# A change to a kernel

A Trainium2 kernel in Tile for eight cores. Each change is traced through the code before it is run; then its result is given, and at the end why.

## The inputs

From the reference program:

~~~python
D_MODEL = 1024
BATCH = 1
SEQ = 2048
DEPTH = 1
D_RNN = D_MODEL
RNN_BLOCKS = 16
RNN_BLOCK = D_RNN // RNN_BLOCKS
CONV_WIDTH = 4
LRU_C = 8.0
N_HEADS = 8
HEAD_DIM = D_MODEL // (2 * N_HEADS)
V_DIM = 2 * HEAD_DIM
D_QK = N_HEADS * 2 * HEAD_DIM
D_ATTN = N_HEADS * V_DIM
Q_BLOCK = 128
SPLIT_SIZES = (D_RNN, D_RNN, D_QK, D_QK, D_ATTN, D_ATTN, 2 * D_MODEL)
D_IN_TOTAL = sum(SPLIT_SIZES)
NORM_EPS = 1e-6
kernel_name = "hawk_diffattn_gated_parallel_block"
_first_inputs = setup_float32
_narrow_inputs = setup_float32
~~~

The reference program's inputs, by name, type and shape, before any split over the cores:

~~~text
x: bfloat16 [1, 2048, 1024]
pre_g: bfloat16 [1, 1024]
post_g: bfloat16 [1, 1024]
w_in: bfloat16 [1, 1024, 8192]
conv_w: bfloat16 [1, 4, 1024]
conv_b: bfloat16 [1, 1024]
lru_wa: bfloat16 [1, 16, 64, 64]
lru_ba: bfloat16 [1, 16, 64]
lru_wx: bfloat16 [1, 16, 64, 64]
lru_bx: bfloat16 [1, 16, 64]
lru_a: bfloat16 [1, 1024]
attn_lq1: bfloat16 [1, 64]
attn_lk1: bfloat16 [1, 64]
attn_lq2: bfloat16 [1, 64]
attn_lk2: bfloat16 [1, 64]
subln_g: bfloat16 [1, 128]
w_br_rnn: bfloat16 [1, 1024, 1024]
w_br_attn: bfloat16 [1, 1024, 1024]
w_out: bfloat16 [1, 1024, 1024]
~~~

## The kernel

This version passes the check below.

~~~python
import concourse.bass as bass
import concourse.tile as tile
from concourse import mybir
from concourse.kernels.custom_comms.mesh import tile_mesh_alltoall_device
from concourse.replica_groups import get_cc_xor_peer_info
ALL = ("core_a", "core_b", "hbm")
F32 = mybir.dt.float32
BF = mybir.dt.bfloat16
ACT = mybir.ActivationFunctionType
ALU = mybir.AluOpType
AX = mybir.AxisListType
GROUPS = [list(range(8))]
EPS = 1e-6
LAM_INIT = 0.2
BOUND = 64.0
THR = (BOUND * 8.0) ** 2
def input_shard_spec():
    return {
        "conv_w": (None, None, ALL),
        "conv_b": (None, ALL),
        "lru_wa": (None, ALL, None, None),
        "lru_wx": (None, ALL, None, None),
        "lru_ba": (None, ALL, None),
        "lru_bx": (None, ALL, None),
        "lru_a": (None, ALL),
    }
def kernel(tc, ins, outs):
    nc = tc.nc
    out = outs[0]
    pid = nc.sync.partition_id()
    V, S, G, T = nc.vector, nc.scalar, nc.gpsimd, nc.tensor
    from contextlib import ExitStack
    with ExitStack() as st:
        cst = st.enter_context(tc.tile_pool(name="cst", bufs=1))
        big = st.enter_context(tc.tile_pool(name="big", bufs=1))
        ov = st.enter_context(tc.tile_pool(name="ov", bufs=1))
        wk = st.enter_context(tc.tile_pool(name="wk", bufs=2))
        sm = st.enter_context(tc.tile_pool(name="sm", bufs=4))
        pp = st.enter_context(tc.tile_pool(name="pp", bufs=2, space=bass.MemoryType.PSUM))
        ps_s = st.enter_context(tc.tile_pool(name="pss", bufs=2, space=bass.MemoryType.PSUM))
        ps_o = st.enter_context(tc.tile_pool(name="pso", bufs=2, space=bass.MemoryType.PSUM))
        ET = mybir.EngineType
        man = ExitStack()
        man.enter_context(tc.manual_schedule(engines={ET.PE, ET.SP, ET.Pool}))
        ug = [[ov.tile([128, 8, 4, 128], BF, name=f"ug{p}{h}", offset=p * 16384 + h * 8192) for h in range(2)] for p in range(2)]
        wgm = ov.tile([128, 8, 2048], BF, name="wgm", offset=32768)
        wA = ov.tile([128, 8, 6, 128], BF, name="wA", offset=81920)
        xo = big.tile([128, 2, 1024], BF, name="xo")
        for p in range(2):
            nc.sync.dma_start(out=xo[:, p, :], in_=ins["x"][0, bass.ds(pid * 128 + p * 1024, 128), :])
        wv = ins["w_in"].rearrange("o (t p) f -> p (o t) f", p=128)
        def load_wA(part):
            return nc.sync.dma_start(out=wA[:, :, part, :], in_=wv[:, :, bass.ds(pid * 128 + part * 1024, 128)])
        def load_wgm(c):
            c0, c1 = c
            return nc.sync.dma_start(out=wgm[:, :, c0:c1], in_=wv[:, :, 6144 + c0:6144 + c1])
        load_wgm((0, 256))
        load_wA(2)
        load_wA(3)
        prm = cst.tile([32, 128], BF, name="prm")
        V.memset(prm[:], 0.0)
        S.dma_start(out=prm[0:8, :], in_=ins["pre_g"][0].rearrange("(t p) -> t p", p=128))
        S.dma_start(out=prm[8:12, :], in_=ins["conv_w"][0])
        S.dma_start(out=prm[12:13, :], in_=ins["conv_b"][:, :])
        S.dma_start(out=prm[13:14, :], in_=ins["lru_ba"][0].rearrange("g j -> (g j)").unsqueeze(0))
        G.dma_start(out=prm[14:15, :], in_=ins["lru_bx"][0].rearrange("g j -> (g j)").unsqueeze(0))
        G.dma_start(out=prm[15:16, :], in_=ins["lru_a"][:, :])
        G.dma_start(out=prm[16:17, :], in_=ins["subln_g"][:, :])
        ident = cst.tile([128, 128], BF, name="ident")
        G.memset(ident[:], 1.0)
        G.affine_select(out=ident[:], in_=ident[:], pattern=[[-1, 128]], compare_op=ALU.is_equal, fill=0.0, base=0, channel_multiplier=1)
        mhalf = cst.tile([128, 8], F32, name="mhalf")
        G.memset(mhalf[:], -0.5)
        def rsqrt(dst, src, n):
            G.tensor_tensor(dst, src, mhalf[:, 0:n], ALU.pow)
        qz = big.tile([128, 2, 2048], BF, name="qz")
        kz = big.tile([128, 2, 2048], BF, name="kz")
        lo, hi = slice(0, 64), slice(64, 128)
        V.memset(kz[hi, 0, :], 0.0)
        V.memset(kz[lo, 1, :], 0.0)
        uo = big.tile([128, 2, 8, 128], BF, name="uo")
        prmf = cst.tile([128, 32], F32, name="prmf")
        uns = []
        for p in range(2):
            sq = wk.tile([128, 1024], BF, tag="sq", name="sq", bufs=1)
            ss = sm.tile([128, 1], F32, tag="ss", name="ss")
            S.activation(sq[:], xo[:, p, :], ACT.Square, accum_out=ss[:])
            ms = sm.tile([128, 1], F32, tag="ms", name="ms")
            V.tensor_scalar(ms[:], ss[:], 1.0 / 1024, EPS, ALU.mult, ALU.add)
            rs = sm.tile([128, 1], F32, tag="rs", name="rs")
            rsqrt(rs[:], ms[:], 1)
            un = wk.tile([128, 1024], BF, tag="un", name="un")
            V.tensor_scalar(un[:], xo[:, p, :], rs[:], None, ALU.mult)
            uns.append(un)
        late = []
        with tc.collective(replica_groups=GROUPS, shared_outs=[ug[p][h][:] for p in range(2) for h in range(2)], sems=4, stream="u") as cc:
            incs = []
            for p in range(2):
                for h in range(2):
                    pt = ps_s.tile([128, 4, 128], BF, tag="s", name="pt")
                    for t in range(4):
                        T.transpose(pt[:, t, :], uns[p][:, (h * 4 + t) * 128:(h * 4 + t + 1) * 128], ident[:])
                    if p == 0 and h == 0:
                        ppr = pp.tile([128, 32], BF, tag="p", name="ppr")
                        T.transpose(ppr[:], prm[:], ident[0:32, 0:32])
                        V.tensor_copy(prmf[:], ppr[:])
                    V.tensor_tensor(uo[:, p, h * 4:h * 4 + 4, :], pt[:], prmf[:, h * 4:h * 4 + 4].unsqueeze(2).to_broadcast([128, 4, 128]), ALU.mult)
                    k = p * 2 + h
                    incs.append(cc.remote_dma_broadcast_einops(
                        ug[p][h][:].rearrange("p r t k -> p r (t k)"), uo[:, p, h * 4:h * 4 + 4, :].rearrange("p t k -> p (t k)"),
                        remote_sem=cc.sems[k], repeat="R p f -> S p R f"))
            trig = cc.last_trigger.ins.name
            for k in range(4):
                cc.wait_inc(cc.sems[k], incs[k], acquire=[ug[k // 2][k % 2][:]])
        for f, arg in ((load_wA, 4), (load_wA, 5), (load_wA, 0), (load_wA, 1), (load_wgm, (256, 1024)), (load_wgm, (1024, 2048))):
            ld = f(arg)
            if not late:
                tc.add_manual_dep(ld.ins, trig, mybir.DependencyInfo(mybir.DependencyClass.Sync, mybir.DependencyReason.DATA), reason="loads after the sends")
            late.append(ld)
        wg = cst.tile([128, 2, 128], BF, name="wg")
        V.memset(wg[:], 0.0)
        for i, n in enumerate(("lru_wa", "lru_wx")):
            for g in range(2):
                nc.sync.dma_start(out=wg[g * 64:(g + 1) * 64, i, g * 64:(g + 1) * 64], in_=ins[n][0, g])
        lam_in = cst.tile([128, 4, 64], BF, name="lam_in")
        for i, n in enumerate(("attn_lq1", "attn_lk1", "attn_lq2", "attn_lk2")):
            nc.sync.dma_start(out=lam_in[:, i, :], in_=ins[n][0, :].partition_broadcast(128))
        post_b = cst.tile([128, 1024], BF, name="post_b")
        nc.sync.dma_start(out=post_b[:], in_=ins["post_g"][0, :].partition_broadcast(128))
        G.memset(qz[hi, 0, :], 0.0)
        G.memset(qz[lo, 1, :], 0.0)
        bones = cst.tile([128, 128], BF, name="bones")
        G.memset(bones[:], 0.0)
        G.memset(bones[0:64, 0:64], 1.0)
        G.memset(bones[64:128, 64:128], 1.0)
        onec = cst.tile([128, 1], BF, name="onec")
        G.memset(onec[:], 1.0)
        xr = big.tile([128, 3 + 2048], BF, name="xr")
        G.memset(xr[:, 0:3], 0.0)
        va = big.tile([128, 16, 129], BF, name="va")
        G.memset(va[:, :, 128:129], 1.0)
        for r in (64, 96):
            G.memset(kz[r:r + 1, 0, :], 1.0)
            G.memset(kz[r - 64:r - 63, 1, :], 1.0)
        hb = cst.tile([128, 2], F32, name="hb")
        V.tensor_scalar(hb[:], prmf[:, 13:15], 0.5, None, ALU.mult)
        cwf = prmf[:, 8:12]
        ab = cst.tile([128, 4], F32, name="ab")
        S.activation(ab[:, 0:1], prmf[:, 15:16], ACT.Abs)
        S.activation(ab[:, 0:1], ab[:, 0:1], ACT.Exp, scale=-1.0)
        S.activation(ab[:, 0:1], ab[:, 0:1], ACT.Ln, bias=1.0)
        V.tensor_scalar(ab[:, 1:2], prmf[:, 15:16], -1.0, 0.0, ALU.mult, ALU.max)
        V.tensor_tensor(ab[:, 2:3], ab[:, 0:1], ab[:, 1:2], ALU.add)
        sp4 = cst.tile([128, 2], F32, name="sp4")
        V.tensor_scalar(sp4[:, 0:1], ab[:, 2:3], 4.0, None, ALU.mult)
        V.tensor_scalar(sp4[:, 1:2], ab[:, 2:3], -4.0, None, ALU.mult)
        subf = cst.tile([128, 1], F32, name="subf")
        V.tensor_scalar(subf[:], prmf[:, 16:17], (1.0 - LAM_INIT) * 0.5, None, ALU.mult)
        gt = big.tile([128, 2, 8, 256], BF, name="gt")
        def gm_unit(u):
            ps = pp.tile([128, 2, 256], F32, tag="p", name="ps")
            for j in range(2):
                col = (u * 2 + j) * 128
                for t in range(8):
                    T.matmul(ps[:, j, :], wgm[:, t, col:col + 128], uo[:, :, t, :], start=t == 0, stop=t == 7)
                if j == 0:
                    yield
            tg = wk.tile([128, 2, 256], BF, tag="tg", name="tg", bufs=1)
            S.activation(tg[:], ps[:], ACT.Tanh, scale=0.5)
            d = (u % 4) * 2
            V.tensor_scalar(gt[:, u // 4, d:d + 2, :], tg[:], 0.5, 0.5, ALU.mult, ALU.add)
            yield
        for _ in gm_unit(0):
            pass
        def mm(ps, part, c, ts):
            for t in ts:
                T.matmul(ps, wA[:, t, part, :], ug[c // 2][t // 4][:, (c % 2) * 4:(c % 2) * 4 + 4, t % 4, :], start=t == 0, stop=t == 7)
        nmx = cst.tile([128, 2, 4], F32, name="nmx")
        def qk_mm(tiles, p, h):
            for cc_ in range(2):
                for n in range(2):
                    mm(tiles[cc_][:, n, :], 2 + n, p * 2 + cc_, range(h * 4, h * 4 + 4))
        def qk_evac(tiles, p):
            res = []
            for cc_ in range(2):
                c = p * 2 + cc_
                tk = slice(c * 512, (c + 1) * 512)
                for n, z in ((0, qz), (1, kz)):
                    ps = tiles[cc_][:, n, :]
                    V.tensor_copy(z[lo, 0, tk], ps[lo, :])
                    if n == 0:
                        V.tensor_copy(z[hi, 1, tk], ps[hi, :])
                    else:
                        S.copy(z[hi, 1, tk], ps[hi, :])
                    sqn = wk.tile([128, 512], BF, tag="sqn", name="sqn", bufs=4)
                    S.activation(sqn[:], ps, ACT.Square)
                    res.append((n, c, sqn))
            return res
        def qk_norm(res):
            for n, c, sqn in res:
                pn = ps_o.tile([128, 512], F32, tag="o", name="pn")
                T.matmul(pn[:], bones[:], sqn[:], start=True, stop=True)
                V.reduce_max(nmx[:, n, c:c + 1], pn[:], axis=AX.X)
        t0 = [ps_s.tile([128, 2, 512], F32, tag="s", name="pqk") for _ in range(2)]
        qk_mm(t0, 0, 0)
        qk_mm(t0, 0, 1)
        r0 = qk_evac(t0, 0)
        t1 = [ps_s.tile([128, 2, 512], F32, tag="s", name="pqk") for _ in range(2)]
        qk_mm(t1, 1, 0)
        qk_norm(r0)
        qk_mm(t1, 1, 1)
        r1 = qk_evac(t1, 1)
        sza = big.tile([128, 16, 128], BF, name="sza")
        def vza(u):
            ps = pp.tile([128, 2, 256], F32, tag="p", name="ps")
            for j in range(2):
                ti = u * 2 + j
                for t in range(8):
                    T.matmul(ps[:, j, :], ug[ti // 8][t // 4][:, ti % 8, t % 4, :], wA[:, t, 4:6, :], start=t == 0, stop=t == 7)
            ti = u * 2
            V.tensor_copy(va[:, ti:ti + 2, 0:128], ps[:, :, 0:128])
            tz = wk.tile([128, 2, 128], F32, tag="tz", name="tz")
            S.activation(tz[:], ps[:, :, 128:256], ACT.Tanh, scale=0.5)
            V.scalar_tensor_tensor(sza[:, ti:ti + 2, :], tz[:], 1.0, ps[:, :, 128:256], ALU.add, ALU.mult)
        yrs = big.tile([128, 8, 2, 128], BF, name="yrs")
        a = ov.tile([128, 2048], F32, name="a", offset=65536)
        m2 = ov.tile([128, 2048], F32, name="m2", offset=73728)
        bb = ov.tile([128, 2048], F32, name="bb", offset=94208)
        for u in range(3):
            vza(u)
        qk_norm(r1)
        nm2 = cst.tile([128, 4], F32, name="nm2")
        V.tensor_reduce(nm2[:, 0:2], nmx[:], AX.X, ALU.max)
        V.tensor_tensor(nm2[:, 2:3], nm2[:, 0:1], nm2[:, 1:2], ALU.mult)
        okb = cst.tile([128, 1], BF, name="okb")
        V.tensor_scalar(okb[:], nm2[:, 2:3], THR, None, ALU.is_le)
        for u in range(3, 6):
            vza(u)
        pk = ps_o.tile([1, 1], F32, tag="o", name="pk")
        T.matmul(pk[:], okb[:], onec[:], start=True, stop=True)
        oki = cst.tile([1, 1], mybir.dt.int32, name="oki")
        V.tensor_copy(oki[:], pk[:])
        for u in range(6, 8):
            vza(u)
        lam_t = cst.tile([128, 64], F32, name="lam_t")
        lam_s = cst.tile([128, 4], F32, name="lam_s")
        for i in range(2):
            V.scalar_tensor_tensor(lam_t[:], lam_in[:, 2 * i, :], 1.0, lam_in[:, 2 * i + 1, :], ALU.mult, ALU.mult, accum_out=lam_s[:, i:i + 1])
        S.activation(lam_s[:, 0:2], lam_s[:, 0:2], ACT.Exp)
        V.tensor_tensor(lam_s[:, 2:3], lam_s[:, 0:1], lam_s[:, 1:2], ALU.subtract)
        lam = cst.tile([128, 1], F32, name="lam")
        V.tensor_scalar(lam[:], lam_s[:, 2:3], LAM_INIT, None, ALU.add)
        man.close()
        nok = nc.values_load(oki[0:1, 0:1], min_val=0, max_val=128)
        with tc.If(nok < 128, preferred_fallthrough_block=False):
            nmz = big.tile([128, 2, 128], BF, name="nmz")
            V.memset(nmz[:], 0.0)
            for i in range(16):
                qs = slice(i * 128, (i + 1) * 128)
                nk = (i + 1) * 128
                nch = (nk + 511) // 512
                mx = sm.tile([128, 2, 4], F32, tag="mx", name="mx")
                for c in range(2):
                    for ch in range(nch):
                        w = min(512, nk - ch * 512)
                        ps = pp.tile([128, 512], F32, tag="p", name="ps")
                        last = ch == nch - 1
                        T.matmul(ps[:, 0:w], qz[:, c, qs], kz[:, c, ch * 512:ch * 512 + w], start=True, stop=True)
                        if last:
                            dm = wk.tile([128, 128], F32, tag="dm", name="dm")
                            V.tensor_copy(dm[:], ps[:, w - 128:w])
                            G.affine_select(out=dm[:], in_=dm[:], pattern=[[-1, 128]], compare_op=ALU.is_ge, fill=-3e38, base=0, channel_multiplier=1)
                            V.reduce_max(mx[:, c, ch:ch + 1], dm[:], axis=AX.X)
                            if w > 128:
                                m1 = sm.tile([128, 1], F32, tag="m1", name="m1")
                                V.reduce_max(m1[:], ps[:, 0:w - 128], axis=AX.X)
                                V.tensor_tensor(mx[:, c, ch:ch + 1], mx[:, c, ch:ch + 1], m1[:], ALU.max)
                        else:
                            V.reduce_max(mx[:, c, ch:ch + 1], ps[:], axis=AX.X)
                nf = sm.tile([128, 2], F32, tag="nf", name="nf")
                V.tensor_reduce(nf[:], mx[:, :, 0:nch], AX.X, ALU.max, negate=True)
                for c in range(2):
                    r = 64 - 64 * c
                    V.tensor_copy(nmz[:, c, r:r + 1], nf[:, c:c + 1])
                    V.tensor_tensor(nmz[:, c, r + 32:r + 33], nf[:, c:c + 1], nmz[:, c, r:r + 1], ALU.subtract)
                    pm = ps_o.tile([128, 128], BF, tag="o", name="pm")
                    T.transpose(pm[:], nmz[:, c, :], ident[:])
                    for rr in (r, r + 32):
                        V.tensor_copy(qz[rr:rr + 1, c, qs], pm[rr:rr + 1, :])
        man2 = ExitStack()
        man2.enter_context(tc.manual_schedule(engines={ET.PE, ET.SP}))
        W = {}
        def xr_proj(c):
            ps = pp.tile([128, 512], F32, tag="p", name="ps")
            mm(ps[:], 0, c, range(4))
            yield
            mm(ps[:], 0, c, range(4, 8))
            V.tensor_copy(xr[:, 3 + c * 512:3 + (c + 1) * 512], ps[:])
            xc = wk.tile([128, 512], F32, tag="xc", name="xc", bufs=1)
            V.tensor_scalar(xc[:], xr[:, c * 512:c * 512 + 512], cwf[:, 0:1], prmf[:, 12:13], ALU.mult, ALU.add)
            for k in range(1, 3):
                V.scalar_tensor_tensor(xc[:], xr[:, c * 512 + k:c * 512 + k + 512], cwf[:, k:k + 1], xc[:], ALU.mult, ALU.add)
            xb = W[f"xb{c}"] = wk.tile([128, 512], BF, tag="xb", name="xb")
            V.scalar_tensor_tensor(xb[:], xr[:, c * 512 + 3:c * 512 + 515], cwf[:, 3:4], xc[:], ALU.mult, ALU.add)
            yield
        def lru(c):
            xb = W[f"xb{c}"]
            tk = slice(c * 512, (c + 1) * 512)
            pr = pp.tile([128, 512], F32, tag="p", name="pr")
            T.matmul(pr[:], wg[:, 0, :], xb[:], start=True, stop=True)
            tr = wk.tile([128, 512], F32, tag="tr", name="tr")
            S.activation(tr[:], pr[:], ACT.Tanh, bias=hb[:, 0:1], scale=0.5)
            pi = pp.tile([128, 512], F32, tag="p", name="pi")
            T.matmul(pi[:], wg[:, 1, :], xb[:], start=True, stop=True)
            ti_ = wk.tile([128, 512], F32, tag="ti", name="ti_", bufs=1)
            S.activation(ti_[:], pi[:], ACT.Tanh, bias=hb[:, 1:2], scale=0.5)
            S.activation(a[:, tk], tr[:], ACT.Exp, bias=sp4[:, 1:2], scale=sp4[:, 1:2])
            th = wk.tile([128, 512], F32, tag="th", name="th", bufs=1)
            S.activation(th[:], tr[:], ACT.Tanh, bias=sp4[:, 0:1], scale=sp4[:, 0:1])
            V.tensor_tensor(tr[:], a[:, tk], a[:, tk], ALU.mult)
            V.scalar_tensor_tensor(m2[:, tk], tr[:], 1.0, th[:], ALU.add, ALU.mult)
            V.scalar_tensor_tensor(bb[:, tk], ti_[:], 1.0, xb[:], ALU.add, ALU.mult)
        def scan(c):
            tk = slice(c * 512, (c + 1) * 512)
            if c == 0:
                S.activation(m2[:], m2[:], ACT.Sqrt)
            V.scalar_tensor_tensor(bb[:, tk], bb[:, tk], 0.5, m2[:, tk], ALU.mult, ALU.mult)
            h = m2
            V.tensor_tensor_scan(h[:, tk], a[:, tk], bb[:, tk], 0.0 if c == 0 else h[:, c * 512 - 1:c * 512], ALU.mult, ALU.add)
        def zr_proj(c):
            tk = slice(c * 512, (c + 1) * 512)
            ps = pp.tile([128, 512], F32, tag="p", name="ps")
            mm(ps[:], 1, c, range(4))
            yield
            mm(ps[:], 1, c, range(4, 8))
            tz2 = wk.tile([128, 512], F32, tag="tz2", name="tz2", bufs=1)
            S.activation(tz2[:], ps[:], ACT.Tanh, scale=0.5)
            V.scalar_tensor_tensor(tz2[:], tz2[:], 1.0, ps[:], ALU.add, ALU.mult)
            s0 = (c % 2) * 4
            V.scalar_tensor_tensor(
                yrs[:, s0:s0 + 4, c // 2, :], m2[:, tk].rearrange("p (s k) -> p s k", s=4), 0.5,
                tz2[:].rearrange("p (s k) -> p s k", s=4), ALU.mult, ALU.mult)
            yield
        def rnn():
            yield from xr_proj(0)
            yield from xr_proj(1)
            lru(0)
            yield from xr_proj(2)
            lru(1)
            yield from xr_proj(3)
            lru(2)
            lru_last = zr_proj(0)
            next(lru_last)
            lru(3)
            for c in range(4):
                scan(c)
            next(lru_last)
            yield
            for c in range(1, 4):
                yield from zr_proj(c)
            W["yrv"] = ov.tile([128, 8, 2, 128], BF, name="yrv", offset=90112)
            tile_mesh_alltoall_device(
                tc, W["yrv"][:].rearrange("p r a k -> p r (a k)"), yrs[:].rearrange("p r a k -> p r (a k)"), replica_groups=GROUPS, stream="r")
            for n, o, src in (("wbr", 0, "w_br_rnn"), ("wba", 16384, "w_br_attn"), ("wo", 65536, "w_out")):
                W[n] = ov.tile([128, 8, 1024], BF, name=n, offset=o)
                nc.sync.dma_start(out=W[n][:], in_=ins[src].rearrange("o (t p) f -> p (o t) f", p=128))
        def gms():
            for u in range(1, 8):
                yield from gm_unit(u)
        def br_r(p):
            if p == 0:
                W["trg"] = ov.tile([128, 2, 8, 128], BF, name="trg", offset=81920)
            pk_ = slice(p * 128, (p + 1) * 128)
            for d4 in range(2):
                ps = pp.tile([128, 4, 128], F32, tag="p", name="ps")
                for j in range(4):
                    dt = d4 * 4 + j
                    for e in range(8):
                        T.matmul(ps[:, j, :], W["wbr"][:, e, dt * 128:(dt + 1) * 128], W["yrv"][:, e, p, :], start=e == 0, stop=e == 7)
                    if j == 1:
                        yield
                V.tensor_tensor(W["trg"][:, p, d4 * 4:d4 * 4 + 4, :], ps[:], gt[:, 0, d4 * 4:d4 * 4 + 4, pk_], ALU.mult)
                yield
        yas = [big.tile([128, 8, 128], BF, name=f"yas{p}") for p in range(2)]
        yav = [big.tile([128, 8, 128], BF, name=f"yav{p}") for p in range(2)]
        def tail(p):
            pk_ = slice(p * 128, (p + 1) * 128)
            mT = ov.tile([128, 8, 128], BF, name=f"mT{p}", offset=86016 + p * 2048)
            for d4 in range(2):
                ps = pp.tile([128, 4, 128], F32, tag="p", name="ps")
                for j in range(4):
                    dt = d4 * 4 + j
                    for e in range(8):
                        T.matmul(ps[:, j, :], W["wba"][:, e, dt * 128:(dt + 1) * 128], yav[p][:, e, :], start=e == 0, stop=e == 7)
                    if j == 1:
                        yield
                tm = wk.tile([128, 4, 128], F32, tag="tm", name="tm", bufs=1)
                V.tensor_tensor(tm[:], ps[:], gt[:, 1, d4 * 4:d4 * 4 + 4, pk_], ALU.mult)
                V.tensor_tensor(mT[:, d4 * 4:d4 * 4 + 4, :], tm[:], W["trg"][:, p, d4 * 4:d4 * 4 + 4, :], ALU.add)
                yield
            yy = wk.tile([128, 2, 512], F32, tag="yy", name="yy", bufs=1)
            s2 = sm.tile([128, 2], F32, tag="s2", name="s2")
            ysq = wk.tile([128, 512], BF, tag="sq", name="ysq", bufs=1)
            for n in range(2):
                ps = pp.tile([128, 512], F32, tag="p", name="ps")
                for dt in range(8):
                    T.matmul(ps[:], mT[:, dt, :], W["wo"][:, dt, n * 512:(n + 1) * 512], start=dt == 0, stop=dt == 7)
                    if dt == 3:
                        yield
                S.activation(ysq[:], ps[:], ACT.Square, accum_out=s2[:, n:n + 1])
                V.scalar_tensor_tensor(yy[:, n, :], ps[:], 32.0, post_b[:, n * 512:(n + 1) * 512], ALU.mult, ALU.mult)
                if n == 0:
                    yield
            ms = sm.tile([128, 1], F32, tag="ms", name="ms")
            V.tensor_scalar(ms[:], s2[:, 1:2], s2[:, 0:1], 1024.0 * EPS, ALU.add, ALU.add)
            rs = sm.tile([128, 1], F32, tag="rs", name="rs")
            rsqrt(rs[:], ms[:], 1)
            ot = wk.tile([128, 1024], BF, tag="un", name="ot")
            for n in range(2):
                cs = slice(n * 512, (n + 1) * 512)
                V.scalar_tensor_tensor(ot[:, cs], yy[:, n, :], rs[:], xo[:, p, cs], ALU.mult, ALU.add)
            og = ov.tile([128, 8, 1024], BF, name=f"og{p}", offset=32768 + p * 16384)
            with tc.collective(replica_groups=GROUPS, shared_outs=[og[:]], sems=2, stream=f"o{p}") as cc:
                for arm in tc.SwitchCoreId([ET.Pool], n=256):
                    me = arm.logical % 8
                    to = get_cc_xor_peer_info(arm.logical, me, node_id_4=arm.node_id_4)
                    for n in range(2):
                        cs = slice(n * 512, (n + 1) * 512)
                        cc.remote_dma(og[:, me, cs], ot[:, cs], remote_sem=cc.sems[n], pid=to.peer_pid,
                                      routing_id=to.peer_routing_id, dma_engine_mask=to.peer_dma_mask)
                    if me == 0:
                        inc = sum(
                            bin(get_cc_xor_peer_info(arm.logical ^ r, r, node_id_4=arm.node_id_4).peer_dma_mask).count("1")
                            for r in range(8))
                        for n in range(2):
                            cc.wait_inc(cc.sems[n], inc, acquire=[og[:, :, n * 512:(n + 1) * 512]])
            with tc.If(pid == 0, preferred_fallthrough_block=True):
                for n in range(2):
                    cs = slice(n * 512, (n + 1) * 512)
                    nc.sync.dma_start(
                        out=out[0, p * 1024:(p + 1) * 1024, cs].rearrange("(r k) f -> k r f", r=8), in_=og[:, :, cs]
                    )
            yield
        batches = [(i, j0, min(4, i + 1 - j0)) for i in range(16) for j0 in range(0, i + 1, 4)]
        pts, pos = {}, {}
        def emit_S(b):
            i, j0, n = batches[b]
            qs = slice(i * 128, (i + 1) * 128)
            ps = ps_s.tile([128, 4, 2, 128], F32, tag="s", name="ps")
            for jj in range(n):
                j = j0 + jj
                for c in range(2):
                    T.matmul(ps[:, jj, c, :], kz[:, c, j * 128:(j + 1) * 128], qz[:, c, qs], start=True, stop=True)
            pt = wk.tile([128, 4, 2, 128], BF, tag="pt", name="pt", bufs=3)
            S.activation(pt[:, 0:n], ps[:, 0:n], ACT.Exp, scale=0.125)
            if j0 + n == i + 1:
                G.affine_select(out=pt[:, n - 1], in_=pt[:, n - 1], pattern=[[0, 2], [1, 128]], compare_op=ALU.is_ge, fill=0.0, base=0, channel_multiplier=-1)
            pts[b] = pt
        def emit_AV(b):
            i, j0, n = batches[b]
            if j0 == 0:
                pos[i] = ps_o.tile([128, 2, 256], F32, tag="o", name="po")
            po, pt = pos[i], pts.pop(b)
            for jj in range(n):
                j = j0 + jj
                for c in range(2):
                    T.matmul(po[:, c, 0:129], pt[:, jj, c, :], va[:, j, :], start=j == 0 and c == 0, stop=j == i, skip_group_check=True)
            if j0 + n < i + 1:
                return None
            ri = sm.tile([128, 2], F32, tag="ri", name="ri")
            V.reciprocal(ri[:], po[:, :, 128])
            l2 = sm.tile([128, 1], F32, tag="l2", name="l2")
            V.tensor_tensor(l2[:], ri[:, 1:2], lam[:], ALU.mult)
            t2 = wk.tile([128, 128], F32, tag="t2", name="t2")
            V.tensor_scalar(t2[:], po[:, 1, 0:128], l2[:], None, ALU.mult)
            o = wk.tile([128, 128], F32, tag="o", name="o")
            V.scalar_tensor_tensor(o[:], po[:, 0, 0:128], ri[:, 0:1], t2[:], ALU.mult, ALU.subtract)
            osq = wk.tile([128, 128], F32, tag="osq", name="osq")
            ss = sm.tile([128, 1], F32, tag="ss", name="ss")
            V.scalar_tensor_tensor(osq[:], o[:], 1.0, o[:], ALU.mult, ALU.mult, accum_out=ss[:])
            ms = sm.tile([128, 1], F32, tag="ms", name="ms")
            V.tensor_scalar(ms[:], ss[:], 1.0 / 128, EPS, ALU.mult, ALU.add)
            rs = sm.tile([128, 1], F32, tag="rs", name="rs")
            rsqrt(rs[:], ms[:], 1)
            ya = wk.tile([128, 128], BF, tag="ya", name="ya", bufs=3)
            V.scalar_tensor_tensor(ya[:], o[:], rs[:], sza[:, i, :], ALU.mult, ALU.mult)
            return ya
        def emit_T(i, ya):
            pm = pp.tile([128, 128], BF, tag="p", name="pm")
            T.transpose(pm[:], ya[:], ident[:])
            V.tensor_scalar(yas[i // 8][:, i % 8, :], pm[:], subf[:], None, ALU.mult)
            if i % 8 == 7:
                tile_mesh_alltoall_device(tc, yav[i // 8][:], yas[i // 8][:], replica_groups=GROUPS, stream=f"a{i // 8}")
        def chain():
            yield from rnn()
            yield from gms()
            yield from br_r(0)
            yield from tail(0)
        fill = chain()
        pend = []
        emit_S(0)
        for b in range(len(batches)):
            if b + 1 < len(batches):
                emit_S(b + 1)
            next(fill, None)
            ya = emit_AV(b)
            pend = [(d - 1, i, y) for d, i, y in pend]
            while pend and pend[0][0] <= 0:
                emit_T(*pend.pop(0)[1:])
            if ya is not None:
                pend.append((2, batches[b][0], ya))
        held = br_r(1)
        next(held)
        next(held)
        for _, i, y in pend:
            emit_T(i, y)
        for _ in fill:
            pass
        for _ in held:
            pass
        for _ in tail(1):
            pass
        man2.close()
~~~

## The check

Each version is built for the chip and then run in the instruction-level simulator with its race detector on. The run must end, and the outputs must be finite and agree with the reference within bounds. A version can fail by a data race, a semaphore race, a deadlock, NaN or inf, wrong values, a read of memory that it has not written, or a refusal by the build. The simulator fills memory that was never written with NaN and refuses most reads of bytes that still belong to an earlier tile. Tile gives a tile its slot at its first write; tiles of one tag take their slots in the order in which the code first writes them, while other ready work may be reordered; a deadlock over slots is found when the kernel is built. The race detector takes semaphore waits and drains, with what follows from them, as order. Queue order serves between TensorE's matmuls and transposes, except in the row-tile case below; on another engine it does not order a compute instruction's write after an earlier compute instruction's read, whatever the distance. It also counts as data races, when nothing orders them, two engines on one PSUM bank and 32-partition quadrant, reads included; two matmuls from different row tiles of one tiling mode into one bank and quadrant; and two Pool instructions in which different Q7 cores both read or both write the same 16 partitions, the cores being counted from each operand's start partition. A wait on an engine's compute instruction covers its earlier compute instructions. Most reads of SBUF or PSUM bytes last written under another tensor's name are refused, padding included.

## Change 1, to the kernel above

~~~diff
--- before.py
+++ after.py
@@ -37,7 +37,7 @@
         wk = st.enter_context(tc.tile_pool(name="wk", bufs=2))
         sm = st.enter_context(tc.tile_pool(name="sm", bufs=4))
         pp = st.enter_context(tc.tile_pool(name="pp", bufs=2, space=bass.MemoryType.PSUM))
-        ps_s = st.enter_context(tc.tile_pool(name="pss", bufs=2, space=bass.MemoryType.PSUM))
+        ps_s = st.enter_context(tc.tile_pool(name="pss", bufs=4, space=bass.MemoryType.PSUM))
         ps_o = st.enter_context(tc.tile_pool(name="pso", bufs=2, space=bass.MemoryType.PSUM))
         ET = mybir.EngineType
         man = ExitStack()
@@ -80,6 +80,9 @@
         V.memset(kz[lo, 1, :], 0.0)
         uo = big.tile([128, 2, 8, 128], BF, name="uo")
         prmf = cst.tile([128, 32], F32, name="prmf")
+        ppr = pp.tile([128, 32], BF, tag="p", name="ppr")
+        T.transpose(ppr[:], prm[:], ident[0:32, 0:32])
+        V.tensor_copy(prmf[:], ppr[:])
         uns = []
         for p in range(2):
             sq = wk.tile([128, 1024], BF, tag="sq", name="sq", bufs=1)
@@ -90,7 +93,8 @@
             rs = sm.tile([128, 1], F32, tag="rs", name="rs")
             rsqrt(rs[:], ms[:], 1)
             un = wk.tile([128, 1024], BF, tag="un", name="un")
-            V.tensor_scalar(un[:], xo[:, p, :], rs[:], None, ALU.mult)
+            for h in range(2):
+                V.tensor_scalar(un[:, h * 512:(h + 1) * 512], xo[:, p, h * 512:(h + 1) * 512], rs[:], None, ALU.mult)
             uns.append(un)
         late = []
         with tc.collective(replica_groups=GROUPS, shared_outs=[ug[p][h][:] for p in range(2) for h in range(2)], sems=4, stream="u") as cc:
@@ -100,10 +104,6 @@
                     pt = ps_s.tile([128, 4, 128], BF, tag="s", name="pt")
                     for t in range(4):
                         T.transpose(pt[:, t, :], uns[p][:, (h * 4 + t) * 128:(h * 4 + t + 1) * 128], ident[:])
-                    if p == 0 and h == 0:
-                        ppr = pp.tile([128, 32], BF, tag="p", name="ppr")
-                        T.transpose(ppr[:], prm[:], ident[0:32, 0:32])
-                        V.tensor_copy(prmf[:], ppr[:])
                     V.tensor_tensor(uo[:, p, h * 4:h * 4 + 4, :], pt[:], prmf[:, h * 4:h * 4 + 4].unsqueeze(2).to_broadcast([128, 4, 128]), ALU.mult)
                     k = p * 2 + h
                     incs.append(cc.remote_dma_broadcast_einops(
@@ -177,50 +177,51 @@
                 T.matmul(ps, wA[:, t, part, :], ug[c // 2][t // 4][:, (c % 2) * 4:(c % 2) * 4 + 4, t % 4, :], start=t == 0, stop=t == 7)
         nmx = cst.tile([128, 2, 4], F32, name="nmx")
         def qk_mm(tiles, p, h):
-            for cc_ in range(2):
-                for n in range(2):
-                    mm(tiles[cc_][:, n, :], 2 + n, p * 2 + cc_, range(h * 4, h * 4 + 4))
+            for g in range(4):
+                mm(tiles[g][:], 2 + g % 2, p * 2 + g // 2, range(h * 4, h * 4 + 4))
         def qk_evac(tiles, p):
             res = []
-            for cc_ in range(2):
-                c = p * 2 + cc_
+            for g in range(4):
+                c, n = p * 2 + g // 2, g % 2
                 tk = slice(c * 512, (c + 1) * 512)
-                for n, z in ((0, qz), (1, kz)):
-                    ps = tiles[cc_][:, n, :]
-                    V.tensor_copy(z[lo, 0, tk], ps[lo, :])
-                    if n == 0:
-                        V.tensor_copy(z[hi, 1, tk], ps[hi, :])
-                    else:
-                        S.copy(z[hi, 1, tk], ps[hi, :])
-                    sqn = wk.tile([128, 512], BF, tag="sqn", name="sqn", bufs=4)
-                    S.activation(sqn[:], ps, ACT.Square)
-                    res.append((n, c, sqn))
+                ps = tiles[g]
+                sqn = wk.tile([128, 512], BF, tag="sqn", name="sqn", bufs=4)
+                if n == 0:
+                    V.tensor_copy(qz[lo, 0, tk], ps[lo, :])
+                    V.tensor_copy(qz[hi, 1, tk], ps[hi, :])
+                    S.activation(sqn[:], ps[:], ACT.Square)
+                else:
+                    S.copy(kz[lo, 0, tk], ps[lo, :])
+                    S.copy(kz[hi, 1, tk], ps[hi, :])
+                    S.activation(sqn[:], ps[:], ACT.Square)
+                res.append((n, c, sqn))
             return res
         def qk_norm(res):
             for n, c, sqn in res:
                 pn = ps_o.tile([128, 512], F32, tag="o", name="pn")
                 T.matmul(pn[:], bones[:], sqn[:], start=True, stop=True)
                 V.reduce_max(nmx[:, n, c:c + 1], pn[:], axis=AX.X)
-        t0 = [ps_s.tile([128, 2, 512], F32, tag="s", name="pqk") for _ in range(2)]
+        t0 = [ps_s.tile([128, 512], F32, tag="s", name="pqk") for _ in range(4)]
         qk_mm(t0, 0, 0)
         qk_mm(t0, 0, 1)
         r0 = qk_evac(t0, 0)
-        t1 = [ps_s.tile([128, 2, 512], F32, tag="s", name="pqk") for _ in range(2)]
+        t1 = [ps_s.tile([128, 512], F32, tag="s", name="pqk") for _ in range(4)]
         qk_mm(t1, 1, 0)
         qk_norm(r0)
         qk_mm(t1, 1, 1)
         r1 = qk_evac(t1, 1)
         sza = big.tile([128, 16, 128], BF, name="sza")
         def vza(u):
-            ps = pp.tile([128, 2, 256], F32, tag="p", name="ps")
+            pl, tg_ = ((pp, "p"), (ps_s, "s"))[u % 2]
+            ps = pl.tile([128, 2, 256], F32, tag=tg_, name="ps")
             for j in range(2):
                 ti = u * 2 + j
                 for t in range(8):
                     T.matmul(ps[:, j, :], ug[ti // 8][t // 4][:, ti % 8, t % 4, :], wA[:, t, 4:6, :], start=t == 0, stop=t == 7)
             ti = u * 2
-            V.tensor_copy(va[:, ti:ti + 2, 0:128], ps[:, :, 0:128])
             tz = wk.tile([128, 2, 128], F32, tag="tz", name="tz")
             S.activation(tz[:], ps[:, :, 128:256], ACT.Tanh, scale=0.5)
+            V.tensor_copy(va[:, ti:ti + 2, 0:128], ps[:, :, 0:128])
             V.scalar_tensor_tensor(sza[:, ti:ti + 2, :], tz[:], 1.0, ps[:, :, 128:256], ALU.add, ALU.mult)
         yrs = big.tile([128, 8, 2, 128], BF, name="yrs")
         a = ov.tile([128, 2048], F32, name="a", offset=65536)
@@ -297,7 +298,7 @@
             mm(ps[:], 0, c, range(4, 8))
             V.tensor_copy(xr[:, 3 + c * 512:3 + (c + 1) * 512], ps[:])
             xc = wk.tile([128, 512], F32, tag="xc", name="xc", bufs=1)
-            V.tensor_scalar(xc[:], xr[:, c * 512:c * 512 + 512], cwf[:, 0:1], prmf[:, 12:13], ALU.mult, ALU.add)
+            S.activation(xc[:], xr[:, c * 512:c * 512 + 512], ACT.Identity, bias=prmf[:, 12:13], scale=cwf[:, 0:1])
             for k in range(1, 3):
                 V.scalar_tensor_tensor(xc[:], xr[:, c * 512 + k:c * 512 + k + 512], cwf[:, k:k + 1], xc[:], ALU.mult, ALU.add)
             xb = W[f"xb{c}"] = wk.tile([128, 512], BF, tag="xb", name="xb")
@@ -317,14 +318,14 @@
             S.activation(a[:, tk], tr[:], ACT.Exp, bias=sp4[:, 1:2], scale=sp4[:, 1:2])
             th = wk.tile([128, 512], F32, tag="th", name="th", bufs=1)
             S.activation(th[:], tr[:], ACT.Tanh, bias=sp4[:, 0:1], scale=sp4[:, 0:1])
-            V.tensor_tensor(tr[:], a[:, tk], a[:, tk], ALU.mult)
+            G.tensor_tensor(tr[:], a[:, tk], a[:, tk], ALU.mult)
             V.scalar_tensor_tensor(m2[:, tk], tr[:], 1.0, th[:], ALU.add, ALU.mult)
             V.scalar_tensor_tensor(bb[:, tk], ti_[:], 1.0, xb[:], ALU.add, ALU.mult)
         def scan(c):
             tk = slice(c * 512, (c + 1) * 512)
             if c == 0:
                 S.activation(m2[:], m2[:], ACT.Sqrt)
-            V.scalar_tensor_tensor(bb[:, tk], bb[:, tk], 0.5, m2[:, tk], ALU.mult, ALU.mult)
+            G.tensor_tensor(bb[:, tk], bb[:, tk], m2[:, tk], ALU.mult)
             h = m2
             V.tensor_tensor_scan(h[:, tk], a[:, tk], bb[:, tk], 0.0 if c == 0 else h[:, c * 512 - 1:c * 512], ALU.mult, ALU.add)
         def zr_proj(c):
@@ -338,25 +339,33 @@
             V.scalar_tensor_tensor(tz2[:], tz2[:], 1.0, ps[:], ALU.add, ALU.mult)
             s0 = (c % 2) * 4
             V.scalar_tensor_tensor(
-                yrs[:, s0:s0 + 4, c // 2, :], m2[:, tk].rearrange("p (s k) -> p s k", s=4), 0.5,
+                yrs[:, s0:s0 + 4, c // 2, :], m2[:, tk].rearrange("p (s k) -> p s k", s=4), 0.25,
                 tz2[:].rearrange("p (s k) -> p s k", s=4), ALU.mult, ALU.mult)
             yield
+        gmi = [None]
+        def gms():
+            for u in range(1, 8):
+                yield from gm_unit(u)
         def rnn():
+            g = gmi[0] = gms()
+            def gm(n):
+                for _ in range(n):
+                    next(g)
+                    yield
             yield from xr_proj(0)
             yield from xr_proj(1)
             lru(0)
+            yield from gm(2)
             yield from xr_proj(2)
             lru(1)
+            yield from gm(2)
             yield from xr_proj(3)
             lru(2)
-            lru_last = zr_proj(0)
-            next(lru_last)
+            yield from gm(2)
             lru(3)
+            yield from gm(1)
             for c in range(4):
                 scan(c)
-            next(lru_last)
-            yield
-            for c in range(1, 4):
                 yield from zr_proj(c)
             W["yrv"] = ov.tile([128, 8, 2, 128], BF, name="yrv", offset=90112)
             tile_mesh_alltoall_device(
@@ -364,9 +373,6 @@
             for n, o, src in (("wbr", 0, "w_br_rnn"), ("wba", 16384, "w_br_attn"), ("wo", 65536, "w_out")):
                 W[n] = ov.tile([128, 8, 1024], BF, name=n, offset=o)
                 nc.sync.dma_start(out=W[n][:], in_=ins[src].rearrange("o (t p) f -> p (o t) f", p=128))
-        def gms():
-            for u in range(1, 8):
-                yield from gm_unit(u)
         def br_r(p):
             if p == 0:
                 W["trg"] = ov.tile([128, 2, 8, 128], BF, name="trg", offset=81920)
@@ -399,20 +405,24 @@
                 V.tensor_tensor(mT[:, d4 * 4:d4 * 4 + 4, :], tm[:], W["trg"][:, p, d4 * 4:d4 * 4 + 4, :], ALU.add)
                 yield
             yy = wk.tile([128, 2, 512], F32, tag="yy", name="yy", bufs=1)
-            s2 = sm.tile([128, 2], F32, tag="s2", name="s2")
+            s2 = sm.tile([128, 4], F32, tag="s2", name="s2")
             ysq = wk.tile([128, 512], BF, tag="sq", name="ysq", bufs=1)
-            for n in range(2):
+            yf = yy[:].rearrange("p n f -> p (n f)")
+            for n, (c0, w) in enumerate(((0, 512), (512, 256), (768, 256))):
+                cs = slice(c0, c0 + w)
                 ps = pp.tile([128, 512], F32, tag="p", name="ps")
                 for dt in range(8):
-                    T.matmul(ps[:], mT[:, dt, :], W["wo"][:, dt, n * 512:(n + 1) * 512], start=dt == 0, stop=dt == 7)
-                    if dt == 3:
+                    T.matmul(ps[:, 0:w], mT[:, dt, :], W["wo"][:, dt, cs], start=dt == 0, stop=dt == 7)
+                    if dt == 3 and n == 0:
                         yield
-                S.activation(ysq[:], ps[:], ACT.Square, accum_out=s2[:, n:n + 1])
-                V.scalar_tensor_tensor(yy[:, n, :], ps[:], 32.0, post_b[:, n * 512:(n + 1) * 512], ALU.mult, ALU.mult)
-                if n == 0:
+                S.activation(ysq[:, 0:w], ps[:, 0:w], ACT.Square, accum_out=s2[:, n:n + 1])
+                V.scalar_tensor_tensor(yf[:, cs], ps[:, 0:w], 32.0, post_b[:, cs], ALU.mult, ALU.mult)
+                if n < 2:
                     yield
+                if n == 1:
+                    V.tensor_scalar(s2[:, 3:4], s2[:, 1:2], s2[:, 0:1], 1024.0 * EPS, ALU.add, ALU.add)
             ms = sm.tile([128, 1], F32, tag="ms", name="ms")
-            V.tensor_scalar(ms[:], s2[:, 1:2], s2[:, 0:1], 1024.0 * EPS, ALU.add, ALU.add)
+            V.tensor_tensor(ms[:], s2[:, 2:3], s2[:, 3:4], ALU.add)
             rs = sm.tile([128, 1], F32, tag="rs", name="rs")
             rsqrt(rs[:], ms[:], 1)
             ot = wk.tile([128, 1024], BF, tag="un", name="ot")
@@ -441,17 +451,17 @@
                         out=out[0, p * 1024:(p + 1) * 1024, cs].rearrange("(r k) f -> k r f", r=8), in_=og[:, :, cs]
                     )
             yield
-        batches = [(i, j0, min(4, i + 1 - j0)) for i in range(16) for j0 in range(0, i + 1, 4)]
+        batches = [(i, j0, min(2, i + 1 - j0)) for i in range(16) for j0 in range(0, i + 1, 2)]
         pts, pos = {}, {}
         def emit_S(b):
             i, j0, n = batches[b]
             qs = slice(i * 128, (i + 1) * 128)
-            ps = ps_s.tile([128, 4, 2, 128], F32, tag="s", name="ps")
+            ps = ps_s.tile([128, 2, 2, 128], F32, tag="s", name="ps")
             for jj in range(n):
                 j = j0 + jj
                 for c in range(2):
                     T.matmul(ps[:, jj, c, :], kz[:, c, j * 128:(j + 1) * 128], qz[:, c, qs], start=True, stop=True)
-            pt = wk.tile([128, 4, 2, 128], BF, tag="pt", name="pt", bufs=3)
+            pt = wk.tile([128, 2, 2, 128], BF, tag="pt", name="pt", bufs=6)
             S.activation(pt[:, 0:n], ps[:, 0:n], ACT.Exp, scale=0.125)
             if j0 + n == i + 1:
                 G.affine_select(out=pt[:, n - 1], in_=pt[:, n - 1], pattern=[[0, 2], [1, 128]], compare_op=ALU.is_ge, fill=0.0, base=0, channel_multiplier=-1)
@@ -493,22 +503,30 @@
                 tile_mesh_alltoall_device(tc, yav[i // 8][:], yas[i // 8][:], replica_groups=GROUPS, stream=f"a{i // 8}")
         def chain():
             yield from rnn()
-            yield from gms()
+            yield from gmi[0]
             yield from br_r(0)
             yield from tail(0)
         fill = chain()
         pend = []
-        emit_S(0)
-        for b in range(len(batches)):
-            if b + 1 < len(batches):
-                emit_S(b + 1)
-            next(fill, None)
+        AHEAD = 3
+        nb = len(batches)
+        cost = [n + 1 for _, _, n in batches]
+        used, done, total = 0, 0, 39
+        for b in range(AHEAD):
+            emit_S(b)
+        for b in range(nb):
+            if b + AHEAD < nb:
+                emit_S(b + AHEAD)
+            used += cost[b]
+            while done < total * used // sum(cost):
+                next(fill, None)
+                done += 1
             ya = emit_AV(b)
             pend = [(d - 1, i, y) for d, i, y in pend]
             while pend and pend[0][0] <= 0:
                 emit_T(*pend.pop(0)[1:])
             if ya is not None:
-                pend.append((2, batches[b][0], ya))
+                pend.append((4 if batches[b][0] > 4 else 5, batches[b][0], ya))
         held = br_r(1)
         next(held)
         next(held)
~~~

### Trace

1. The diff in order:
   - `ps_s` goes from 2 to 4 slots.
   - The `ppr` transpose and `prmf` copy move ahead of the `uns` loop.
   - `un` is written in two halves.
   - `qk_mm`/`qk_evac` use four one-bank tiles per pass, with the `kz` copies on ScalarE.
   - `vza` alternates `pp` and `ps_s`, and swaps Tanh and copy.
   - `xc` starts by an `Identity` activation.
   - Two multiplies in `lru`/`scan` move to Pool, and the constant 0.5 becomes 0.25 in `zr_proj`.
   - `rnn` interleaves gate units through `gm(n)`, on tag "p" of `pp`.
   - `tail` splits its columns 512/256/256, with `s2` widened to 4.
   - Batches are of 2 keys, with `pt` bufs 6, `AHEAD = 3`, fill paced by cost, and transpose delays of 4 or 5.

2. PSUM space. `pp` has 2 slots, `ps_s` 4 and `ps_o` 2. The largest "s" tile is now `[128, 512]` or `[128, 2, 2, 128]` in F32, 2048 bytes, which is one bank. The sum is 2 + 4 + 2 = 8 banks, exactly the 8 banks that the Trainium skill's PSUM page gives.

3. Early `ppr`. Its inputs are `prm` (memset, then seven DMAs) and `ident[0:32, 0:32]`, all issued above it. Rows 17 to 31 hold the memset zeros. `prmf` is first read afterwards, by the `uo` multiply. Closed. The halves of `un` cover 0:512 and 512:1024, all that the transposes read.

4. The q/k pass. Does `t1` starve? PE order is t0 both halves, t1 first half, `qk_norm(r0)`, t1 second half. Each `t1` slot needs only the copies and Square of a finished `t0` tile. The `sqn` tag has 4 slots: r1's four Squares need r0's four `bones` matmuls, which precede t1's second half on PE. So no cycle. For g = 0..3, `g % 2` gives n and `g // 2` the chunk, the same in both functions. `kz[lo, 0]` and `kz[hi, 1]` are still the written halves, and the ones rows lie in the others. Odd `vza` units take "s" slots freed by evacuations that depend on nothing later. Closed.

5. Arithmetic. ACTIVATE computes `func(scale * in + bias)`, so `Identity` with per-partition `cwf[:, 0:1]` and `prmf[:, 12:13]` equals the removed multiply-add. Dropping 0.5 in `scan` doubles `bb`, hence `h`, linearly, carry included; 0.25 restores `yrs`. The Pool operands are F32 SBUF tiles over 128 partitions, and none is PSUM. Sqrt over all of `m2` comes at `scan(0)`, after `lru(3)`.

6. `tail`. The widths 512 + 256 + 256 cover 1024. `s2[:, 3]` holds the first two sums plus the epsilon term, and `ms` adds column 2. Every column read is written first. Closed.

7. Attention batches. Three to four "s" tiles are live at once: `emit_S(b + 3)` needs the slot of batch b − 1, whose Exp waits on nothing later on PE. Exp of batch b + 3 needs one of six `pt` slots, and at most four are unread. Closed.

8. Tag "p" has two slots, and PE is under `manual_schedule`, so its instructions keep code order. Which fill steps leave a "p" tile open at a yield? `xr_proj`, `zr_proj` and `gm_unit` all do at their first yield. Numbering the `next(fill)` calls:
   - 1–4: xr 0 and 1.
   - 5–6: lru 0 and unit 1, both halves.
   - 7–8: xr 2; 9–10: unit 2; 11–12: xr 3; 13–14: unit 3.
   - 15: lru 3, then `gm(1)`, which runs only the j = 0 half of unit 4.
   - 16–17: zr 0; 18–19: zr 1; 20–21: zr 2; 22–23: zr 3.
   - 24: second half of unit 4, through `yield from gmi[0]`.

   So unit 4's `ps` stays open from step 15 to step 24. It is released by a Tanh that needs the j = 1 matmuls of step 24.

9. At steps 16, 18, 20 and 22 a `zr_proj` tile is open as well: `mm(ps[:], 1, c, range(4))` has run, the second half has not. Both slots are then taken. Does another "p" tile come up at such a moment? `emit_T` allocates `pm` from `pp` with `tag="p"`, so its timing decides.

10. The pacing: costs are 3 for a pair and 2 for a single. Cumulative cost through i = 0..15 is 2, 5, 10, 16, 24, 33, 44, 56, 70, 85, 102, 120, 140, 161, 184, 208. `done` after a batch is `39 * used // 208`.
    - First trip: used 2 gives 0.
    - i = 9 has used 73, 76, 79, 82, 85, hence done 13, 14, 14, 15, 15.
    - i = 10 has used 88, 91, 94, 97, 100, 102, hence done 16, 17, 17, 18, 18, 19.
    - Last trip: used 208 gives 39.

11. The delays: row i = 8 ends at used 70 and is appended with 4. The decrements at 73, 76, 79 and 82 emit its transpose at 82, with done = 15: only unit 4 is open, so one slot is free. Row 9 ends at used 85; its decrements fall at 88, 91, 94 and 97, so `emit_T(9, ya)` runs in the batch with used 97. There done = 18, since 39 · 97 = 3783 and 3783 // 208 = 18.

12. At that point unit 4's `ps` and zr 1's `ps` hold both slots. `T.transpose(pm[:], ya[:], ident[:])` needs a third. zr 1's slot is freed by Tanh and multiply after step 19's matmuls, unit 4's after step 24's; both sets stand behind this transpose on PE. The transpose waits for a slot, and the slot waits for matmuls after the transpose. No reordering on other engines helps, since the blocked chain is on PE.

13. Remaining places: total steps are 16 + 14 + 4 + 8 = 42 against `total = 39`, and the three left are drained by `for _ in fill`. At step 39 one tail tile is open, leaving one slot for `held` and the last transposes, so that end is sound.

14. Forecast: the numbers, banks and operands hold, but the slot cycle on "p" at row 9's transpose is certain on every schedule, and would be found at build. A deadlock is expected.

Verdict before the run: it deadlocks (chance of passing: 4 in 100).

### Result

The version deadlocked.

~~~text
concourse.bass_interp.DeadlockException: Deadlock detected!
Tile og0_3017 (needed by I-3019, InstRemoteDMABroadcastHostgenTriggerAnt from kernel.py::433) is waiting for a slot of tag 'offset=32768 bytes=16384 bufs=1 align_bytes=32' of pool 'ov' (bufs=1); live tiles on the bytes of that tag's free slots: wgm_126.
Tile og1_3752 (needed by I-3754, InstRemoteDMABroadcastHostgenTriggerAnt from kernel.py::433) is waiting for a slot of tag 'offset=49152 bytes=16384 bufs=1 align_bytes=32' of pool 'ov' (bufs=1); live tiles on the bytes of that tag's free slots: wgm_126.
Tile yrv_2343 (needed by I-2346, InstRemoteDMABroadcastHostgenTriggerAnt from custom_comms/mesh.py::135) is waiting for a slot of tag 'offset=90112 bytes=4096 bufs=1 align_bytes=32' of pool 'ov' (bufs=1); live tiles on the bytes of that tag's free slots: wA_127.
Tile wbr_2351 (needed by I-2352, InstDMACopy from kernel.py::375) is waiting for a slot of tag 'offset=0 bytes=16384 bufs=1 align_bytes=32' of pool 'ov' (bufs=1); live tiles on the bytes of that tag's free slots: ug01_123.
Tile pm_2147 (needed by I-2148, InstMatmult from kernel.py::500) is waiting for a slot of tag 'p' of pool 'pp' (bufs=2); all of that tag's slots are held by ps_2036, ps_2138.
If the tiles on a line above must be live at the same time, raise bufs= for their tag or give some of them another tag.
If tiles on the same bytes must be live at the same time, give one of them other bytes, for example with offset= or a larger ring window.
Core 0, ins I-2149, InstTensorScalarPtr from kernel.py::501 deadlocked waiting for instruction I-2148, InstMatmult from kernel.py::500 to complete in instruction I-2149
Core 0, ins I-2151, InstMatmult from kernel.py::463 deadlocked waiting for instruction I-2148, InstMatmult from kernel.py::500 to start in instruction I-2151
Core 0, ins I-2152, InstMatmult from kernel.py::463 deadlocked waiting for instruction I-2151, InstMatmult from kernel.py::463 to start in instruction I-2152
[cut]
~~~

## Trying a fix

Steps 8 to 12 found this fault: `pm_2147` waits for tag 'p', its two slots held by `ps_2036` and `ps_2138`, likely unit 4's and zr 1's. `yield from gm(1)` leaves unit 4 open; it must finish before any `zr_proj` starts, so `gm(2)`.

~~~diff
--- before.py
+++ after.py
@@ -364,5 +364,5 @@
             yield from gm(2)
             lru(3)
-            yield from gm(1)
+            yield from gm(2)
             for c in range(4):
                 scan(c)
~~~

Unit 4 now takes steps 15 and 16, and the zr halves take 17 to 24, so at each yield inside the batch loop at most one 'p' tile is open and `pm` finds the other slot. The step count stays 42 and the end at step 39 is unchanged. No bank or byte is added. The remaining risk is a race or a value fault that the build's deadlock hid, in the moved Pool multiplies or the finer tail. Chance of passing: 85 in 100.

The patched version passed the check.

The run confirms that with unit 4 closed the build ends and the whole change passes; the patched version was not run on a chip. It cures the fault and adds no wait beyond it; it gives up only the split of unit 4 around the `zr_proj` steps. "it must finish before any `zr_proj` starts" is too strong: by the code, dropping the call, so that unit 4 opens after `zr_proj(3)`, would also serve. That is untested, and "likely" marks the guess at the slot holders.

## Why change 1 failed

The deciding rule is that a tag's slots are finite and `manual_schedule` keeps PE in code order: a tile that needs later matmuls for its release cannot yield its slot to an earlier transpose. The rule comes from the check's terms and the code. Before the change, `gms` ran after all of `rnn`, and the early `zr_proj(0)` was opened and closed inside one fill step, so no yield inside the batch loop left more than one tag "p" tile open.

On a chip. The build stops while the instructions are being ordered, so no program exists and nothing reaches a chip.

The trace in hindsight. Steps 8 to 12 decided it, and they hold on recount: unit 4 open from step 15 to step 24, 3783 // 208 = 18, four decrements at 88, 91, 94 and 97, and row 8 escaping at used 82 with done 15.

Step 13's 16 + 14 + 4 + 8 = 42 also holds, and step 39 leaves one tail tile open. The patched version differs from the failing one only in `gm(2)`, so the eight banks, the Pool multiplies, 0.25 and the 512/256/256 split pass together in the simulator; none was run alone.

To carry over. When generators that yield with a PSUM tile open are interleaved on a manually ordered PE, count the open tiles of the tag at every yield, and compare with its slots at each point where other code takes one. Where a partial advance, such as an odd step count over a two-yield unit, leaves a tile open, count that tile at every later yield until it is closed; it is sound as long as a slot is left wherever other code takes one.
